# A change to a kernel

A Trainium2 kernel in Tile. Each change is traced through the code before it is run; then its result is given, and at the end why.

## The inputs

From the reference program:

~~~python
D_MODEL = 2048
BATCH = 1
SEQ = 512
DEPTH = 1
CTX_LEN = 256
GRID_W = 64
HEAD_DIM = 128
DA_HEADS = 8
DA_HALF = HEAD_DIM // 2
MLA_HEADS = 8
MLA_NOPE = 128
MLA_ROPE = 64
MLA_V = 128
Q_RANK = 384
KV_RANK = 256
ROPE_DIM = 64
ROPE_BASE = 10000.0
D_FF = 5632
CONV_W = 3
N_MOD = 6
EPS = 1e-6
Q_BLOCK = 128
DA_WIDTH = DA_HEADS * HEAD_DIM
MLA_WIDTH = MLA_HEADS * MLA_V
MIX_WIDTH = DA_WIDTH + MLA_WIDTH
MLA_QK = MLA_NOPE + MLA_ROPE
IN_WIDTH = 3 * DA_WIDTH + Q_RANK + KV_RANK + MLA_ROPE
DA_SCALE = 1.0 / math.sqrt(DA_HALF)
MLA_SCALE = 1.0 / math.sqrt(MLA_QK)
kernel_name = "hybrid_diffattn_mla_convffn_dit_layer"
_drawn_inputs = setup_inputs
def setup_inputs(seed: int = 0) -> dict:
    key = jax.random.key(seed)
    ks = jax.random.split(key, 24)
    f32 = jnp.float32
    def nrm(k, shape, fan_in, gain=1.0):
        return (gain * fan_in ** -0.5) * jax.random.normal(k, shape, f32)
    def gain(k, shape):
        return 1.0 + 0.05 * jax.random.normal(k, shape, f32)
    L = DEPTH
    return {
        "x": jax.random.normal(ks[0], (BATCH, SEQ, D_MODEL), f32),
        "c": jax.random.normal(ks[1], (BATCH, D_MODEL), f32),
        "ctx": jax.random.normal(ks[2], (BATCH, CTX_LEN, D_MODEL), f32),
        "c_ctx": jax.random.normal(ks[3], (D_MODEL,), f32),
        "w_ada": nrm(ks[4], (L, D_MODEL, N_MOD * D_MODEL), D_MODEL, 0.5),
        "b_ada": 0.02 * jax.random.normal(ks[5], (L, N_MOD * D_MODEL), f32),
        "norm1_w": gain(ks[6], (L, D_MODEL)),
        "w_in": nrm(ks[7], (L, D_MODEL, IN_WIDTH), D_MODEL),
        "q_norm_w": gain(ks[8], (L, Q_RANK)),
        "kv_norm_w": gain(ks[9], (L, KV_RANK)),
        "w_uq": nrm(ks[10], (L, Q_RANK, MLA_HEADS * MLA_QK), Q_RANK),
        "w_ukv": nrm(ks[11], (L, KV_RANK, MLA_HEADS * (MLA_NOPE + MLA_V)), KV_RANK),
        "lambda_q1": 0.1 * jax.random.normal(ks[12], (L, DA_HALF), f32),
        "lambda_k1": 0.1 * jax.random.normal(ks[13], (L, DA_HALF), f32),
        "lambda_q2": 0.1 * jax.random.normal(ks[14], (L, DA_HALF), f32),
        "lambda_k2": 0.1 * jax.random.normal(ks[15], (L, DA_HALF), f32),
        "subln_w": gain(ks[16], (L, HEAD_DIM)),
        "w_o": nrm(ks[17], (L, MIX_WIDTH, D_MODEL), MIX_WIDTH),
        "norm2_w": gain(ks[18], (L, D_MODEL)),
        "w_up": nrm(ks[19], (L, D_MODEL, 2 * D_FF), D_MODEL),
        "conv_w": nrm(ks[20], (L, CONV_W, D_FF), CONV_W),
        "conv_b": 0.02 * jax.random.normal(ks[21], (L, D_FF), f32),
        "w_down": nrm(ks[22], (L, D_FF, D_MODEL), D_FF),
        "final_w": gain(ks[23], (D_MODEL,)),
    }
def setup_inputs(seed=0):
    import zlib
    import numpy as np
    out = dict(_drawn_inputs(seed))
    spreads = {}
    factors = {'norm1_w': 8.0,
     'q_norm_w': 8.0,
     'kv_norm_w': 8.0,
     'w_uq': 3.329,
     'lambda_q1': 7.862,
     'lambda_k1': 3.184,
     'lambda_q2': 64.0,
     'lambda_k2': 7.039,
     'subln_w': 6.104,
     'norm2_w': 3.615,
     'conv_b': 8.0}
    for name, (base, spread) in spreads.items():
        noise = np.random.default_rng([zlib.crc32(name.encode()), seed]).standard_normal(out[name].shape)
        drawn = base * np.exp(spread * noise) if base else spread * noise
        out[name] = __import__('jax').numpy.asarray(drawn.astype(out[name].dtype))
    for name, factor in factors.items():
        out[name] = (out[name] * factor).astype(out[name].dtype)
    return out
~~~

## The kernel

This version passes the check below.

~~~python
import math
from contextlib import ExitStack
import concourse.bass as bass
import concourse.tile as tile
from concourse import mybir
from concourse.masks import make_identity
from concourse._compat import with_exitstack
F32 = mybir.dt.float32
F32R = mybir.dt.float32r
BF16 = mybir.dt.bfloat16
AF = mybir.ActivationFunctionType
ALU = mybir.AluOpType
AX = mybir.AxisListType
PSUM = bass.MemoryType.PSUM
P = 128
D = 2048
KT = D // P
T = 512
C = 256
TT = T + C
GRID_W = 64
NH = 8
QR, KVR = 384, 256
DFF = 5632
NFT = DFF // P
EPS = 1e-6
LAMBDA_INIT = 0.2
DA_SCALE = 1.0 / math.sqrt(64)
MLA_SCALE = 1.0 / math.sqrt(192)
NKEY = TT // P
NQT = T // P
FC = 4
NFC = NFT // FC
NPRE = 2
_SMALL = [("b_ada", 96), ("n1", 16), ("n2", 16), ("fw", 16), ("qn", 3), ("kvn", 2), ("sub", 1),
          ("cw", 3 * NFT), ("cb", NFT), ("lam", 256), ("cc", 2 * KT)]
OFF = {}
_o = 0
for _n, _w in _SMALL:
    OFF[_n] = _o
    _o += _w
NSMALL = _o
@with_exitstack
def layer_kernel(ctx: ExitStack, tc: tile.TileContext, small, rope, c_row, cc_row, x_t, ctx_t, ada, ada_k,
                 w_g0, w_f, w_v, w_uqn, w_uqr, w_ukv, w_o, w_up0, w_up, w_dn, out_t):
    nc = tc.nc
    pe, ve, sc, gp = nc.tensor, nc.vector, nc.scalar, nc.gpsimd
    cst = ctx.enter_context(tc.tile_pool(name="cst", bufs=1))
    dram = ctx.enter_context(tc.tile_pool(name="dram", bufs=1, space=bass.MemoryType.DRAM))
    ps_s = ctx.enter_context(tc.tile_pool(name="ps_s", bufs=2, space=PSUM))
    ps_b = tc.alloc_tile_pool(name="ps_b", bufs=4, space=PSUM)
    wp = ctx.enter_context(tc.tile_pool(name="wp", bufs=3))
    n = [0]
    def nm(s):
        n[0] += 1
        return f"{s}{n[0]}"
    def s_tile():
        return ps_s.tile([P, 1024], F32, tag="s", name=nm("s"))
    def b_tile(tag="b", bufs=4):
        return ps_b.tile([P, 512], F32, tag=tag, name=nm(tag), bufs=bufs)
    def split(dst_h, dst_l, src, scale=None):
        if scale is None:
            sc.copy(dst_h, src)
            ve.tensor_tensor(dst_l, src, dst_h.bitcast(F32), op=ALU.subtract)
        else:
            sc.mul(dst_h, src, scale)
            ve.scalar_tensor_tensor(out=dst_l, in0=src, scalar=scale, in1=dst_h.bitcast(F32),
                                    op0=ALU.mult, op1=ALU.subtract)
    def wblock(src, cols=1024):
        raw = wp.tile([P, 1024], F32, tag="wr", name=nm("wr"))
        nc.sync.dma_start(raw[:, :cols], src)
        hi = wp.tile([P, 1024], F32R, tag="wh", name=nm("wh"))
        lo = wp.tile([P, 1024], F32R, tag="wl", name=nm("wl"))
        split(hi[:, :cols], lo[:, :cols], raw[:, :cols])
        return hi, lo
    def split_tiles(pool, tags, shape, bufs, src, scale=None):
        hl = [pool.tile(shape, F32R, tag=g, name=nm(g), bufs=bufs) for g in tags]
        split(hl[0], hl[1], src, scale)
        return hl
    def mm3(out, st, mv, start, stop, skip=False):
        kw = {"skip_group_check": True} if skip else {}
        pe.matmul(out, st[0], mv[0], start=start, stop=False, **kw)
        pe.matmul(out, st[0], mv[1], start=False, stop=False, **kw)
        pe.matmul(out, st[1], mv[0], start=False, stop=stop, **kw)
    sm = ctx.enter_context(tc.tile_pool(name="sm", bufs=1))
    smt = cst.tile([P, NSMALL], F32, name="smt")
    nc.sync.dma_start(smt, small)
    def col(name, j=0):
        o = OFF[name] + j
        return smt[:, o:o + 1]
    ropet = cst.tile([P, 2, T], F32, name="ropet")
    ident = cst.tile([P, P], F32, name="ident")
    make_identity(nc, ident)
    ones32 = cst.tile([P, P], F32, name="ones32")
    ve.memset(ones32, 1.0)
    epst = cst.tile([P, 1], F32, name="epst")
    ve.memset(epst, EPS)
    modx = cst.tile([P, 96], F32, name="modx")
    modc = cst.tile([P, 16], F32, name="modc")
    a1 = cst.tile([P, 2 * KT], F32, name="a1")
    b1 = cst.tile([P, KT], F32, name="b1")
    a2 = cst.tile([P, KT], F32, name="a2")
    neglam = cst.tile([P, 1], F32, name="neglam")
    subs = cst.tile([P, 1], F32, name="subs")
    silu_c = dram.tile([1, D], F32, name="silu_c")
    q0_d = dram.tile([2, P, T], F32, name="q0_d")
    cq_d = [dram.tile([2, P, T], F32, name=f"cq_d{i}") for i in range(3)]
    ckv_d = [dram.tile([2, P, TT], F32, name=f"ckv_d{i}") for i in range(2)]
    o_d = [dram.tile([P, T], F32, name=f"o_d{h}") for h in range(NH)]
    kr_d = dram.tile([2, P, TT], F32, name="kr_d")
    k_d = [dram.tile([2, P, TT], F32, name=f"k_d{h}") for h in range(NH)]
    v_d = [dram.tile([4, P, 2, NKEY, P], F32, name=f"v_d{i}") for i in range(2)]
    def apply_rope(out, ps, tmp):
        t2 = tmp()
        ve.tensor_tensor(out, ps, ropet[:, 0, :], op=ALU.mult)
        ve.stream_shuffle(t2, ps, mask=[i ^ 16 for i in range(32)])
        ve.tensor_tensor(t2, t2, ropet[:, 1, :], op=ALU.mult)
        ve.tensor_tensor(out, out, t2, op=ALU.add)
    def exp_ln_tables():
        tc.keep_in_program_order(sc.preload_act_table_set("natural_log_exp_and_others"))
    def rstd(out, ssq, dim, t1, t2):
        sc.activation(out, ssq, AF.Ln, bias=epst, scale=1.0 / dim)
        sc.activation(out, out, AF.Exp, scale=-0.5)
        ve.tensor_scalar(out=t1, in0=ssq, scalar1=1.0 / dim, scalar2=EPS, op0=ALU.mult, op1=ALU.add)
        ve.scalar_tensor_tensor(out=t2, in0=out, scalar=-0.5, in1=out, op0=ALU.mult, op1=ALU.mult)
        ve.tensor_tensor(t2, t2, t1, op=ALU.mult)
        ve.scalar_tensor_tensor(out=out, in0=t2, scalar=1.5, in1=out, op0=ALU.add, op1=ALU.mult)
    def gemv(pool, j, srcs, bufs=2):
        w = pool.tile([P, D], F32, tag="ada", name=nm("ada"), bufs=bufs)
        nc.sync.dma_start(w, ada[j])
        for i, (vec, dst) in enumerate(srcs):
            junk = w if i == len(srcs) - 1 else pool.tile([P, D], BF16, tag="junk", name=nm("junk"), bufs=1)
            ve.tensor_tensor_reduce(out=junk, in0=w, in1=vec, op0=ALU.mult, op1=ALU.add, scale=1.0,
                                    scalar=col("b_ada", j), accum_out=dst[:, j:j + 1])
    ap_ = tc.alloc_tile_pool(name="ap", bufs=32, side="right")
    def a2k(dt=F32):
        return ap_.tile([P, 512], dt, tag="a2k", name=nm("a2k"))
    hcp = tc.alloc_tile_pool(name="hcp", bufs=17)
    def c2k(dt=F32):
        return hcp.tile([P, 512], dt, tag="c2k", name=nm("c2k"))
    st = tc.alloc_tile_pool(name="st", bufs=1, reuse_waits="tile")
    cb = st.tile([P, D], F32, name="cb")
    ccb = st.tile([P, D], F32, name="ccb")
    ccol = smt[:, OFF["cc"]:OFF["cc"] + 2 * KT]
    sc.activation(ccol, ccol, AF.Silu)
    ve.tensor_scalar(out=b1, in0=smt[:, OFF["b_ada"] + 16:OFF["b_ada"] + 32], scalar1=1.0, scalar2=None, op0=ALU.add)
    sqs = st.tile([P, TT], F32, name="sqs")
    g0b = [b_tile() for _ in range(4)]
    acc = g0b[3]
    xs, cs = [], []
    def load_x(kt):
        xt = a2k()
        nc.sync.dma_start(xt, x_t[kt])
        xs.append(xt)
        if kt % 2 == 0:
            ct = c2k()
            nc.sync.dma_start(ct, ctx_t[kt // 2])
            cs.append(ct)
        sq = sqs if kt == 0 else st.tile([P, TT], F32, tag="h", name=nm("sq"), bufs=2)
        sc.square(sq[:, :T], xt)
        sc.square(sq[:, T:], cs[-1][:, (kt % 2) * C:(kt % 2 + 1) * C])
        if kt:
            ve.tensor_tensor(sqs, sqs, sq, op=ALU.add)
    def modulation(g):
        for i in range(2):
            gemv(st, 2 * g + i, [(cb, modx), (ccb, modc)])
        for hf in range(2):
            wk = st.tile([P, 8, 2 * P], F32, tag="adak", name=nm("adak"), bufs=2)
            nc.sync.dma_start(wk, ada_k[g, hf])
            for j in range(8):
                kt = hf * 8 + j
                pe.matmul(acc[:2, :2 * P], ccol[:, 2 * kt:2 * kt + 2], wk[:, j], start=kt == 0, stop=kt == KT - 1)
        row = st.tile([P, TT], F32, tag="h", name=nm("row"), bufs=2)[:2, :2 * P]
        sc.copy(row, acc[:2, :2 * P])
        for i in range(2):
            kt = 2 * g + i
            o = 2 * P + 2 * i
            pe.transpose(acc[:, o:o + 2], row[:, i * P:(i + 1) * P], ident[:2, :2])
            ve.tensor_scalar(out=a1[:, 2 * kt:2 * kt + 2], in0=acc[:, o:o + 2], scalar1=b1[:, kt:kt + 1],
                             scalar2=col("n1", kt), op0=ALU.add, op1=ALU.mult)
    for kt in range(KT):
        load_x(kt)
    for row, wide in ((c_row, cb), (cc_row, ccb)):
        nc.sync.dma_start(wide[0:1], row)
        sc.activation(wide[0:1], wide[0:1], AF.Silu)
        if wide is cb:
            nc.sync.dma_start(silu_c, cb[0:1])
        for j in range(0, D, 512):
            t = b_tile()
            pe.matmul(t, ones32[0:1], wide[0:1, j:j + 512], start=True, stop=True)
            sc.copy(wide[:, j:j + 512], t)
    ssq = s_tile()
    for c0, c1 in ((0, T), (T, TT)):
        pe.matmul(ssq[:, c0:c1], ones32, sqs[:, c0:c1], start=True, stop=True)
    exp_ln_tables()
    rinv = st.tile([P, TT], F32, name="rinv")
    nt2 = st.tile([P, TT], F32, tag="h", name="nt2", bufs=2)
    with tc.high_priority():
        rstd(rinv, ssq[:, :TT], D, sqs, nt2)
    for g in range(NPRE):
        modulation(g)
    nc.sync.dma_start(ropet, rope)
    lt = cst.tile([P, 64], F32, name="lt")
    ls = cst.tile([P, 2], F32, name="ls")
    for i in range(2):
        o = OFF["lam"] + 128 * i
        ve.tensor_tensor_reduce(out=lt, in0=smt[:, o:o + 64], in1=smt[:, o + 64:o + 128], op0=ALU.mult,
                                op1=ALU.add, scale=1.0, scalar=0.0, accum_out=ls[:, i:i + 1])
    tc.keep_in_program_order(sc.activation(ls, ls, AF.Exp))
    ve.tensor_tensor(neglam, ls[:, 1:2], ls[:, 0:1], op=ALU.subtract)
    ve.tensor_scalar(out=neglam, in0=neglam, scalar1=-LAMBDA_INIT, scalar2=None, op0=ALU.add)
    ve.tensor_scalar(out=subs, in0=col("sub"), scalar1=1.0 - LAMBDA_INIT, scalar2=None, op0=ALU.mult)
    hx, hc = [], []
    g0s = [s_tile(), s_tile()]
    lat0 = [g0s[0][:, :512], g0s[0][:, 512:], g0s[1][:, :512], g0s[1][:, 512:], g0b[0]]
    ctx0 = [g0b[1][:, :C], g0b[1][:, C:], g0b[2][:, :C], g0b[2][:, C:]]
    for kt in range(KT):
        with tc.high_priority():
            xt = xs[kt]
            ve.tensor_tensor(xt, xt, rinv[:, :T], op=ALU.mult)
            h = st.tile([P, TT], F32, tag="h", name=nm("h"), bufs=2)
            sc.activation(h[:, :T], xt, AF.Identity, scale=a1[:, 2 * kt:2 * kt + 1], bias=modx[:, kt:kt + 1])
            hh, hl = a2k(F32R), a2k(F32R)
            split(hh, hl, h[:, :T])
            hx.append((hh, hl))
            ct = cs[kt // 2][:, (kt % 2) * C:(kt % 2 + 1) * C]
            if kt % 2 == 0:
                chh, chl = c2k(F32R), c2k(F32R)
            o = (kt % 2) * C
            ve.tensor_tensor(ct, ct, rinv[:, T:], op=ALU.mult)
            sc.activation(h[:, T:], ct, AF.Identity, scale=a1[:, 2 * kt + 1:2 * kt + 2], bias=modc[:, kt:kt + 1])
            split(chh[:, o:o + C], chl[:, o:o + C], h[:, T:])
            hc.append((chh[:, o:o + C], chl[:, o:o + C]))
            wh, wl = wblock(w_g0[kt], 640)
        for f in range(5):
            w = (wh[:, f * P:(f + 1) * P], wl[:, f * P:(f + 1) * P])
            mm3(lat0[f], w, hx[kt], kt == 0, kt == KT - 1)
            if f < 4:
                mm3(ctx0[f], w, hc[kt], kt == 0 and f % 2 == 0, kt == KT - 1, skip=True)
        if kt % 2 == 0 and kt // 2 + NPRE < KT // 2:
            modulation(kt // 2 + NPRE)
    st.release()
    kv = tc.alloc_tile_pool(name="kv", bufs=1, reuse_waits="tile")
    cb = kv.tile([P, D], F32, name="cb1")
    nc.sync.dma_start(cb, silu_c.to_broadcast([P, D]))
    gv = iter([64 + i for i in range(16)] + [48 + i for i in range(16)])
    def next_gemv(pool, count):
        for _ in range(count):
            j = next(gv, None)
            if j is not None:
                gemv(pool, j, [(cb, modx)])
    lo, hi = slice(0, 64), slice(64, 128)
    def rtmp():
        return kv.tile([P, T], F32, tag="rt", name=nm("rt"), bufs=2)
    def keys(dst, lat, co):
        k = rtmp()
        apply_rope(k, lat, rtmp)
        kh, kl = (kv.tile([P, TT], F32R, tag=g, name=nm(g), bufs=2) for g in ("kh", "kl"))
        split(kh[:, :T], kl[:, :T], k)
        split(kh[:, T:], kl[:, T:], co)
        put(dst, (kh, kl))
    def put(dst, hl):
        for i in range(2):
            nc.sync.dma_start(dst[i], hl[i].bitcast(F32))
    def stacked_queries(pool, q, scale, bufs=2):
        qs = [pool.tile([P, T], F32R, tag=f"qs{i}", name=nm("qs"), bufs=bufs) for i in range(2)]
        for i, (r, o) in enumerate(((lo, hi), (hi, lo))):
            sc.mul(qs[i][r], q[r], scale)
            ve.scalar_tensor_tensor(out=qs[i][o], in0=q[r], scalar=scale, in1=qs[i][r].bitcast(F32),
                                    op0=ALU.mult, op1=ALU.subtract)
        return qs
    def latent_norm(tiles, width, dim, wname, dst):
        s = s_tile()
        cuts = [(0, T)] if width == T else [(0, T), (T, width)]
        for i, t in enumerate(tiles):
            q = kv.tile([P, TT], F32, tag="nq", name=nm("nq"), bufs=1)
            sc.square(q[:, :width], t)
            for c0, c1 in cuts:
                pe.matmul(s[:, c0:c1], ones32, q[:, c0:c1], start=i == 0, stop=i == len(tiles) - 1)
        r, t1 = (kv.tile([P, TT], F32, tag=g, name=nm(g), bufs=1) for g in ("nr", "n1"))
        t2 = kv.tile([P, TT], F32, tag="nq", name=nm("n2"), bufs=1)
        rstd(r[:, :width], s[:, :width], dim, t1[:, :width], t2[:, :width])
        for i, t in enumerate(tiles):
            ve.scalar_tensor_tensor(out=t, in0=t, scalar=col(wname, i), in1=r[:, :width], op0=ALU.mult, op1=ALU.mult)
            hl = [kv.tile([P, TT], F32R, tag=g, name=nm(g), bufs=2)[:, :width] for g in ("kh", "kl")]
            split(hl[0], hl[1], t)
            put(dst[i], hl)
    ckv = []
    for i in range(2):
        t = kv.tile([P, TT], F32, tag="lt", name=nm("ckv"), bufs=3)
        sc.copy(t[:, :T], lat0[i])
        sc.copy(t[:, T:], ctx0[i])
        ckv.append(t)
    keys(k_d[0], lat0[2], ctx0[2])
    keys(k_d[1], lat0[3], ctx0[3])
    q = rtmp()
    apply_rope(q, lat0[4], rtmp)
    put(q0_d, stacked_queries(kv, q, DA_SCALE, 1))
    def feature(f, lat, ctxo):
        for hf in range(2):
            wh, wl = wblock(w_f[f, hf])
            for j in range(8):
                kt = hf * 8 + j
                w = (wh[:, j * P:(j + 1) * P], wl[:, j * P:(j + 1) * P])
                mm3(lat, w, hx[kt], kt == 0, kt == KT - 1)
                if ctxo is not None:
                    mm3(ctxo, w, hc[kt], kt == 0, kt == KT - 1)
    latent_norm(ckv, TT, KVR, "kvn", ckv_d)
    for f in range(7):
        lat, co = b_tile(), s_tile()
        feature(f, lat, co[:, :C])
        keys(k_d[f + 2] if f < 6 else kr_d, lat, co[:, :C])
        next_gemv(kv, 3)
    cq = []
    for i in range(3):
        lat = b_tile()
        feature(14 + i, lat, None)
        t = kv.tile([P, TT], F32, tag="lt", name=nm("cq"), bufs=3)[:, :T]
        sc.copy(t, lat)
        cq.append(t)
        next_gemv(kv, 2)
    latent_norm(cq, T, QR, "qn", cq_d)
    for half in range(2):
        s0, s1, b0, b1_ = s_tile(), s_tile(), b_tile(), b_tile()
        vo = [s0[:, :512], s0[:, 512:], s1[:, :512], s1[:, 512:], b0, b1_]
        for kb in range(8):
            wh, wl = wblock(w_v[half, kb])
            for j in range(2):
                kt = kb * 2 + j
                w = (wh[:, j * 512:(j + 1) * 512], wl[:, j * 512:(j + 1) * 512])
                for t in range(NKEY):
                    src, o = (hx[kt], t * P) if t < 4 else (hc[kt], (t - 4) * P)
                    mm3(vo[t], (src[0][:, o:o + P], src[1][:, o:o + P]), w, kt == 0, kt == KT - 1)
            next_gemv(kv, 1)
        for t in range(NKEY):
            for i, g in enumerate(split_tiles(kv, ("kh", "kl"), [P, 4, P], 2, vo[t].rearrange("p (h d) -> p h d", h=4))):
                nc.sync.dma_start(v_d[half][:, :, i, t].rearrange("h p d -> p h d"), g.bitcast(F32))
    kv.release()
    hcp.release()
    ps_b.release()
    ps_b = tc.alloc_tile_pool(name="ps_a", bufs=1, space=PSUM)
    def scores_softmax(mms, pool, tag, bufs, l):
        s = s_tile()
        for c0, c1 in ((0, T), (T, TT)):
            for i, (a, b) in enumerate(mms):
                pe.matmul(s[:, c0:c1], a, b[:, c0:c1], start=i == 0, stop=i == len(mms) - 1)
        m = sm.tile([P, 1], F32, tag="m", name=nm("m"), bufs=4)
        ve.tensor_reduce(out=m, in_=s[:, :TT], axis=AX.X, op=ALU.max, negate=True)
        p = pool.tile([P, TT], F32, tag=tag, name=nm(tag), bufs=bufs)
        sc.activation(p, s[:, :TT], AF.Exp, bias=m, accum_out=l)
        return p
    def weighted_values(pool, ws, v, dst, last=False):
        po = b_tile("po", 1)
        for kt in range(NKEY):
            pt = b_tile("f", 2) if last and kt % 3 else b_tile("pt", 1)
            for qt in range(NQT):
                pe.transpose(pt[:, qt * P:(qt + 1) * P], ws[qt][:, kt * P:(kt + 1) * P], ident)
            wth, wtl = split_tiles(pool, ("wth", "wtl"), [P, T], 2, pt)
            mm3(po, v(kt), (wth, wtl), kt == 0, kt == NKEY - 1)
        sc.copy(dst, po)
    da = tc.alloc_tile_pool(name="da", bufs=1, reuse_waits="tile")
    def da_rtmp():
        return da.tile([P, T], F32, tag="rt", name=nm("rt"), bufs=2)
    def da_queries(h):
        if h == 0:
            qs = [da.tile([P, T], F32R, tag=f"qs{i}", name=nm("qs"), bufs=2) for i in range(2)]
            for i in range(2):
                nc.sync.dma_start(qs[i].bitcast(F32), q0_d[i])
            return qs
        lat = b_tile("f", 2)
        feature(6 + h, lat, None)
        q = da_rtmp()
        apply_rope(q, lat, da_rtmp)
        return stacked_queries(da, q, DA_SCALE)
    def da_head(h, qs):
        ks = da.tile([P, 2, TT], F32R, tag="ks", name=nm("ks"), bufs=2)
        kl = da.tile([P, TT], F32R, tag="kl", name=nm("kl"), bufs=2)
        for r in (lo, hi):
            nc.sync.dma_start(ks[r].bitcast(F32), k_d[h][0].rearrange("(i p) n -> p i n", i=2))
        nc.sync.dma_start(kl.bitcast(F32), k_d[h][1])
        v = da.tile([P, 2, NKEY, P], F32R, tag="v", name=nm("v"), bufs=2)
        nc.sync.dma_start(v.bitcast(F32), v_d[h // 4][h % 4])
        ws = []
        for qt in range(NQT):
            c = slice(qt * P, (qt + 1) * P)
            l = sm.tile([P, 2], F32, tag="l", name=nm("l"), bufs=4)
            ps = [scores_softmax([(qs[i][:, c], ks[:, i]), (qs[i][r, c], kl[r])], da, f"p{i}", (8, 3)[i], l[:, i:i + 1])
                  for i, r in enumerate((lo, hi))]
            rl = sm.tile([P, 2], F32, tag="rl", name=nm("rl"), bufs=4)
            ve.reciprocal(rl, l)
            gp.tensor_scalar(out=ps[1], in0=ps[1], scalar1=rl[:, 1:2], scalar2=neglam, op0=ALU.mult, op1=ALU.mult)
            ve.scalar_tensor_tensor(out=ps[0], in0=ps[0], scalar=rl[:, 0:1], in1=ps[1], op0=ALU.mult, op1=ALU.add)
            ws.append(ps[0])
        o = da.tile([P, T], F32, tag="o", name=nm("o"), bufs=2)
        weighted_values(da, ws, lambda kt: (v[:, 0, kt], v[:, 1, kt]), o)
        nc.sync.dma_start(o_d[h], o)
    for h in range(NH):
        da_head(h, da_queries(h))
    da.release()
    ap_.release()
    bp = ctx.enter_context(tc.tile_pool(name="bp", bufs=16))
    def b2k(dt=F32):
        return bp.tile([P, 512], dt, tag="b2k", name=nm("b2k"))
    oraw = [None] * 16
    mc = tc.alloc_tile_pool(name="mc", bufs=1, side="right", reuse_waits="tile")
    def latents(src, width):
        hl = [mc.tile([P, width], F32R, name=nm("cn")) for _ in range(2)]
        for i in range(2):
            nc.sync.dma_start(hl[i].bitcast(F32), src[i])
        return hl
    cqn = [latents(d, T) for d in cq_d]
    ckvn = [latents(d, TT) for d in ckv_d]
    krh, krl = latents(kr_d, TT)
    ml = tc.alloc_tile_pool(name="ml", bufs=1, side="right", reuse_waits="tile")
    def latent_pair(pr):
        wh, wl = wblock(w_uqr[pr], 384)
        po = b_tile("f", 2)
        for j in range(3):
            mm3(po, (wh[:, j * P:(j + 1) * P], wl[:, j * P:(j + 1) * P]), cqn[j], j == 0, j == 2)
        qr = ml.tile([P, T], F32, tag="qr", name=nm("qr"), bufs=1)
        apply_rope(qr, po, lambda: ml.tile([P, T], F32, tag="rt", name=nm("rt"), bufs=2))
        qs = stacked_queries(ml, qr, MLA_SCALE)
        qn, kn, vs = [], [], []
        qw = wblock(w_uqn[pr], 768)
        kw = wblock(w_ukv[pr])
        def queries_keys(i):
            po = b_tile("f", 2)
            for j in range(3):
                o = i * 384 + j * P
                mm3(po, [w[:, o:o + P] for w in qw], cqn[j], j == 0, j == 2)
            qn.append(split_tiles(ml, ("qnh", "qnl"), [P, T], 2, po, MLA_SCALE))
            t = [ml.tile([P, TT], F32R, tag=g, name=nm(g), bufs=2) for g in ("knh", "knl")]
            for c0, c1 in ((0, T), (T, TT)):
                po = b_tile("f", 2)[:, :c1 - c0]
                for j in range(2):
                    o = i * 256 + j * P
                    mm3(po, [w[:, o:o + P] for w in kw], [c[:, c0:c1] for c in ckvn[j]], j == 0, j == 1)
                split(t[0][:, c0:c1], t[1][:, c0:c1], po)
            kn.append(t)
        queries_keys(0)
        for t in range(NKEY):
            po = b_tile("f", 2)[:, :256]
            for j in range(2):
                o = 512 + j * 256
                mm3(po, [c[:, t * P:(t + 1) * P] for c in ckvn[j]], [w[:, o:o + 256] for w in kw], j == 0, j == 1)
            vs.append(split_tiles(ml, ("mvh", "mvl"), [P, 256], 12, po))
        queries_keys(1)
        return qs, qn, kn, vs
    def sub_norm(h):
        q, rs, t1, t2 = (ml.tile([P, T], F32, tag=g, name=nm(g), bufs=1) for g in ("sq", "sr", "s1", "s2"))
        oraw[h] = b2k()
        nc.sync.dma_start(oraw[h], o_d[h])
        sc.square(q, oraw[h])
        po = b_tile("f", 2)
        pe.matmul(po, ones32, q, start=True, stop=True)
        rstd(rs, po, P, t1, t2)
        ve.scalar_tensor_tensor(out=oraw[h], in0=oraw[h], scalar=subs, in1=rs, op0=ALU.mult, op1=ALU.mult)
    nxt = latent_pair(0)
    for h in range(NH):
        i = h % 2
        if i == 0:
            qs, qn, kn, vs = nxt
        r = slice(64 * i, 64 * i + 64)
        ws = []
        for qt in range(NQT):
            c = slice(qt * P, (qt + 1) * P)
            l = sm.tile([P, 1], F32, tag="ml", name=nm("ml"), bufs=4)
            p = scores_softmax([(qn[i][0][:, c], kn[i][0]), (qn[i][0][:, c], kn[i][1]), (qn[i][1][:, c], kn[i][0]),
                                (qs[i][:, c], krh), (qs[i][r, c], krl[r])], ml, "w", 8, l)
            ve.reciprocal(l, l)
            ve.tensor_scalar(out=p, in0=p, scalar1=l, scalar2=None, op0=ALU.mult)
            ws.append(p)
        if i == 0 and h + 2 < NH:
            nxt = latent_pair(h // 2 + 1)
        sub_norm(h)
        oraw[8 + h] = b2k()
        weighted_values(ml, ws, lambda kt: [v[:, i * P:(i + 1) * P] for v in vs[kt]], oraw[8 + h], h == NH - 1)
    ml.release()
    mc.release()
    ps_b.release()
    ps_b = ctx.enter_context(tc.tile_pool(name="ps_c", bufs=4, space=PSUM))
    ap_ = tc.alloc_tile_pool(name="ap2", bufs=32, side="right", reuse_waits="tile")
    wo = tc.alloc_tile_pool(name="wo", bufs=1, reuse_waits="tile")
    cb = wo.tile([P, D], F32, name="cb2")
    nc.sync.dma_start(cb, silu_c.to_broadcast([P, D]))
    osp = []
    for h in range(16):
        hl = a2k(F32R), a2k(F32R)
        split(hl[0], hl[1], oraw[h])
        osp.append(hl)
    def add_square(pool, ss, x, first):
        if first:
            sc.square(ss, x)
        else:
            q = pool.tile([P, T], F32, tag="sq", name=nm("sq"), bufs=2)[:, :x.shape[1]]
            sc.square(q, x)
            gp.tensor_tensor(out=ss, in0=ss, in1=q, op=ALU.add)
    def token_norm(pool, ss, last):
        n = ss.shape[1]
        po = b_tile()[:, :n]
        pe.matmul(po, ones32, ss, start=True, stop=False)
        for i, x in enumerate(last):
            q = pool.tile([P, T], F32, tag="sq", name=nm("sq"), bufs=2)[:, :n]
            sc.square(q, x)
            pe.matmul(po, ones32, q, start=False, stop=i == len(last) - 1)
        r, t1, t2 = (pool.tile([P, T], F32, tag=g, name=nm(g), bufs=1)[:, :n] for g in ("nr", "n1", "n2"))
        rstd(r, po, D, t1, t2)
        return r
    x1, ss = [], wo.tile([P, T], F32, name="ss")
    gv = iter([32 + i for i in range(16)])
    for g in range(4):
        if g % 2:
            outs = [b_tile() for _ in range(4)]
        else:
            s0, s1 = s_tile(), s_tile()
            outs = [s0[:, :512], s0[:, 512:], s1[:, :512], s1[:, 512:]]
        for kb in range(8):
            next_gemv(wo, 2)
            wh, wl = wblock(w_o[g, kb])
            order = [(j, i) for j in range(2) for i in range(4)]
            for j, i in sorted(order, key=lambda t: t[1]) if kb == 7 else order:
                kt, o = kb * 2 + j, j * 512 + i * P
                mm3(outs[i], (wh[:, o:o + P], wl[:, o:o + P]), osp[kt], kt == 0, kt == 15)
        for i in range(4):
            dt = g * 4 + i
            xr = wo.tile([P, T], F32, tag="xr", name=nm("xr"), bufs=3)
            nc.sync.dma_start(xr, x_t[dt])
            x = b2k()
            ve.scalar_tensor_tensor(out=x, in0=outs[i], scalar=modx[:, 32 + dt:33 + dt], in1=xr,
                                    op0=ALU.mult, op1=ALU.add)
            x1.append(x)
            if g < 3:
                add_square(wo, ss, x, dt == 0)
    for dt in range(KT):
        ve.scalar_tensor_tensor(out=a2[:, dt:dt + 1], in0=modx[:, 64 + dt:65 + dt], scalar=1.0,
                                in1=col("n2", dt), op0=ALU.add, op1=ALU.mult)
    r = token_norm(wo, ss, x1[12:])
    hx = []
    for dt in range(KT):
        t = wo.tile([P, T], F32, tag="xr", name=nm("xn"), bufs=3)
        ve.tensor_tensor(t, x1[dt], r, op=ALU.mult)
        h = wo.tile([P, T], F32, tag="h", name=nm("h"), bufs=2)
        sc.activation(h, t, AF.Identity, scale=a2[:, dt:dt + 1], bias=modx[:, 48 + dt:49 + dt])
        hl = a2k(F32R), a2k(F32R)
        split(hl[0], hl[1], h)
        hx.append(hl)
    wo.release()
    ff = tc.alloc_tile_pool(name="ff", bufs=1, reuse_waits="tile")
    cb = ff.tile([P, D], F32, name="cb3")
    nc.sync.dma_start(cb, silu_c.to_broadcast([P, D]))
    def first_pair():
        ss_ = [s_tile(), s_tile()]
        for kb in range(8):
            wh, wl = wblock(w_up0[kb])
            for j in range(2):
                kt = kb * 2 + j
                for i in range(4):
                    o = j * 512 + i * P
                    mm3(ss_[i // 2][:, (i % 2) * 512:(i % 2 + 1) * 512], (wh[:, o:o + P], wl[:, o:o + P]), hx[kt],
                        kt == 0, kt == KT - 1)
        return [activate(ft, s) for ft, s in enumerate(ss_)]
    def up(ft):
        s = s_tile()
        for i in range(2):
            o = s[:, i * 512:(i + 1) * 512]
            for hf in range(2):
                wh, wl = wblock(w_up[ft - 2, i, hf])
                for j in range(8):
                    kt = hf * 8 + j
                    mm3(o, (wh[:, j * P:(j + 1) * P], wl[:, j * P:(j + 1) * P]), hx[kt], kt == 0, kt == KT - 1)
        return activate(ft, s)
    def activate(ft, s):
        g, u = s[:, :512], s[:, 512:]
        t = ff.tile([P, T], F32, tag="t", name=nm("t"), bufs=2)
        sc.activation(t, g, AF.Identity, scale=col("cw", NFT + ft), bias=col("cb", ft))
        ve.scalar_tensor_tensor(out=t[:, 1:], in0=g[:, :T - 1], scalar=col("cw", ft), in1=t[:, 1:],
                                op0=ALU.mult, op1=ALU.add)
        ve.scalar_tensor_tensor(out=t[:, :T - 1], in0=g[:, 1:], scalar=col("cw", 2 * NFT + ft), in1=t[:, :T - 1],
                                op0=ALU.mult, op1=ALU.add)
        sc.activation(t, t, AF.Silu)
        a = ff.tile([P, T], F32, tag="sq", name=nm("a"), bufs=2)
        ve.tensor_tensor(a, t, u, op=ALU.mult)
        hl = [ff.tile([P, T], F32R, tag=g_, name=nm(g_), bufs=6) for g_ in ("ah", "al")]
        split(hl[0], hl[1], a)
        return hl
    def down(c, acts, ts=slice(0, T), then=None):
        for dp in range(8):
            wh, wl = wblock(w_dn[c, dp])
            for i in range(2):
                dt = dp * 2 + i
                po = b_tile()[:, :ts.stop - ts.start]
                for f in range(FC):
                    o = f * 256 + i * P
                    mm3(po, (wh[:, o:o + P], wl[:, o:o + P]), [a[:, ts] for a in acts[f]], f == 0, f == FC - 1)
                ve.scalar_tensor_tensor(out=x1[dt][:, ts], in0=po, scalar=modx[:, 80 + dt:81 + dt],
                                        in1=x1[dt][:, ts], op0=ALU.mult, op1=ALU.add)
                if then:
                    then(dt)
    for i in range(16):
        gemv(ff, 80 + i, [(cb, modx)])
    acts = first_pair() + [up(ft) for ft in range(2, FC)]
    for c in range(1, NFC):
        nxt = [up(c * FC + f) for f in range(FC)]
        down(c - 1, acts)
        acts = nxt
    norms = []
    for th in range(2):
        ts = slice(th * 256, (th + 1) * 256)
        ss = ff.tile([P, 256], F32, tag="ss", name=nm("ss"), bufs=2)
        down(NFC - 1, acts, ts, lambda dt: add_square(ff, ss, x1[dt][:, ts], dt == 0) if dt < 12 else None)
        norms.append(ss)
    exp_ln_tables()
    for th in range(2):
        ts = slice(th * 256, (th + 1) * 256)
        r = token_norm(ff, norms[th], [x[:, ts] for x in x1[12:]])
        for dt in range(KT):
            y = a2k()[:, :256]
            ve.scalar_tensor_tensor(out=y, in0=x1[dt][:, ts], scalar=col("fw", dt), in1=r, op0=ALU.mult, op1=ALU.mult)
            nc.sync.dma_start(out_t[dt][:, ts], y)
    ff.release()
    ap_.release()
def _rope_tables(np):
    rows = T // GRID_W
    inv = np.float32(10000.0) ** (-np.arange(16, dtype=np.float32) / np.float32(16))
    row = np.repeat(np.arange(rows), GRID_W).astype(np.float32)
    colp = np.tile(np.arange(GRID_W), rows).astype(np.float32)
    out = np.zeros((P, 2, T), np.float32)
    for p in range(P):
        ang = (row if p % 64 < 32 else colp) * inv[p % 16]
        out[p, 0] = np.cos(ang)
        out[p, 1] = np.sin(ang) * (-1 if p % 32 < 16 else 1)
    return out
def _layout(np, i):
    c = np.ascontiguousarray
    cols = lambda v: v.reshape(-1, P).T
    small = [cols(i["b_ada"][0]), cols(i["norm1_w"][0]), cols(i["norm2_w"][0]), cols(i["final_w"]),
             cols(i["q_norm_w"][0]), cols(i["kv_norm_w"][0]), cols(i["subln_w"][0]),
             np.concatenate([cols(i["conv_w"][0][j]) for j in range(3)], 1), cols(i["conv_b"][0])]
    lam = np.concatenate([i[f"lambda_{n}"][0] for n in ("q1", "k1", "q2", "k2")])
    small.append(np.broadcast_to(lam, (P, 256)))
    small.append(np.stack([cols(i["c"][0]), cols(i["c_ctx"])], 2).reshape(P, 2 * KT))
    w_in = i["w_in"][0]
    q, k, v = (w_in[:, j * 1024:(j + 1) * 1024] for j in range(3))
    cqw, ckvw, krw = w_in[:, 3072:3456], w_in[:, 3456:3712], w_in[:, 3712:]
    g0 = np.concatenate([ckvw, k[:, :256], q[:, :128]], 1)
    feats = np.concatenate([k[:, 256:], krw, krw, q[:, 128:], cqw], 1)
    def stationary(w):
        n = w.shape[1] // P
        return c(w.reshape(2, 8, P, n, P).transpose(3, 0, 2, 1, 4).reshape(n, 2, P, 1024))
    uq = i["w_uq"][0].reshape(3, P, NH, 192)
    uqn = uq[..., :128].reshape(3, P, 4, 2, P).transpose(2, 1, 3, 0, 4).reshape(4, P, 768)
    uqr = uq[..., 128:].reshape(3, P, 4, 128).transpose(2, 1, 0, 3).reshape(4, P, 384)
    ukv = i["w_ukv"][0].reshape(2, P, NH, 256)
    ukn = ukv[..., :128].reshape(2, P, 4, 2, P).transpose(2, 1, 3, 0, 4).reshape(4, P, 512)
    uv = ukv[..., 128:].reshape(2, P, 4, 256).transpose(2, 1, 0, 3).reshape(4, P, 512)
    w_up = i["w_up"][0].reshape(2, 8, P, 2, NFT, P)
    w_up0 = w_up[..., :2, :].reshape(8, 2, P, 2, 2, P).transpose(0, 2, 1, 4, 3, 5).reshape(8, P, 1024)
    w_up = w_up[..., 2:, :].transpose(4, 3, 0, 2, 1, 5).reshape(NFT - 2, 2, 2, P, 1024)
    w_dn = i["w_down"][0].reshape(NFC, FC, P, 8, 256).transpose(0, 3, 2, 1, 4).reshape(NFC, 8, P, 1024)
    return {
        "small": c(np.concatenate(small, 1)),
        "rope": _rope_tables(np),
        "c_row": c(i["c"].reshape(1, D)),
        "cc_row": c(i["c_ctx"].reshape(1, D)),
        "x_t": c(i["x"][0].T).reshape(KT, P, T),
        "ctx_t": c(i["ctx"][0].T.reshape(8, 2, P, C).transpose(0, 2, 1, 3)).reshape(8, P, 2 * C),
        "ada": c(i["w_ada"][0].T).reshape(96, P, D),
        "ada_k": c(i["w_ada"][0][:, D:2 * D].reshape(2, 8, P, 8, 2 * P).transpose(3, 0, 2, 1, 4)),
        "w_g0": c(g0.reshape(KT, P, 640)),
        "w_f": stationary(feats),
        "w_v": c(v.reshape(8, 2, P, 2, 512).transpose(3, 0, 2, 1, 4)).reshape(2, 8, P, 1024),
        "w_uqn": c(uqn), "w_uqr": c(uqr), "w_ukv": c(np.concatenate([ukn, uv], 2)),
        "w_o": c(i["w_o"][0].reshape(8, 2, P, 4, 512).transpose(3, 0, 2, 1, 4)).reshape(4, 8, P, 1024),
        "w_up0": c(w_up0), "w_up": c(w_up), "w_dn": c(w_dn),
    }
def kernel(**inputs):
    import numpy as np
    import concourse.bacc as bacc
    from concourse.bass_utils import run_bass_kernel_spmd
    arrays = _layout(np, {k: np.asarray(v) for k, v in inputs.items()})
    nc = bacc.Bacc("TRN2", target_bir_lowering=False, num_devices=1)
    args = {k: nc.dram_tensor(f"in_{k}", a.shape, mybir.dt.from_np(a.dtype), kind="ExternalInput").ap()
            for k, a in arrays.items()}
    out = nc.dram_tensor("out_t", (KT, P, T), F32, kind="ExternalOutput").ap()
    with tile.TileContext(nc) as tc:
        layer_kernel(tc, out_t=out, **args)
    r = run_bass_kernel_spmd(nc, [{f"in_{k}": a for k, a in arrays.items()}], core_ids=[0])
    y = r.results[0]["out_t"]
    return np.ascontiguousarray(y.reshape(D, T).T).reshape(1, T, D)
~~~

## The check

Each version is built for the chip and then run in the instruction-level simulator with its race detector on. The run must end, and the outputs must be finite and agree with the reference within bounds. A version can fail by a data race, a semaphore race, a deadlock, NaN or inf, wrong values, a read of memory that it has not written, or a refusal by the build. The simulator fills memory that was never written with NaN and refuses most reads of bytes that still belong to an earlier tile. Tile gives a tile its slot at its first write; tiles of one tag take their slots in the order in which the code first writes them, while other ready work may be reordered; a deadlock over slots is found when the kernel is built.

## Change 1, to the kernel above

~~~diff
--- before.py
+++ after.py
@@ -180,6 +180,43 @@
                              scalar2=col("n1", kt), op0=ALU.add, op1=ALU.mult)
     for kt in range(KT):
         load_x(kt)
+    ve.tensor_scalar(out=b1, in0=smt[:, OFF["b_ada"] + 16:OFF["b_ada"] + 32], scalar1=1.0, scalar2=None, op0=ALU.add)
+    sqs = st.tile([P, TT], F32, name="sqs")
+    g0b = [b_tile() for _ in range(4)]
+    acc = g0b[3]
+    xs, cs = [], []
+    def load_x(kt):
+        xt = a2k()
+        nc.sync.dma_start(xt, x_t[kt])
+        xs.append(xt)
+        if kt % 2 == 0:
+            ct = c2k()
+            nc.sync.dma_start(ct, ctx_t[kt // 2])
+            cs.append(ct)
+        sq = sqs if kt == 0 else st.tile([P, TT], F32, tag="h", name=nm("sq"), bufs=2)
+        sc.square(sq[:, :T], xt)
+        sc.square(sq[:, T:], cs[-1][:, (kt % 2) * C:(kt % 2 + 1) * C])
+        if kt:
+            ve.tensor_tensor(sqs, sqs, sq, op=ALU.add)
+    def modulation(g):
+        for i in range(2):
+            gemv(st, 2 * g + i, [(cb, modx), (ccb, modc)])
+        for hf in range(2):
+            wk = st.tile([P, 8, 2 * P], F32, tag="adak", name=nm("adak"), bufs=2)
+            nc.sync.dma_start(wk, ada_k[g, hf])
+            for j in range(8):
+                kt = hf * 8 + j
+                pe.matmul(acc[:2, :2 * P], ccol[:, 2 * kt:2 * kt + 2], wk[:, j], start=kt == 0, stop=kt == KT - 1)
+        row = st.tile([P, TT], F32, tag="h", name=nm("row"), bufs=2)[:2, :2 * P]
+        sc.copy(row, acc[:2, :2 * P])
+        for i in range(2):
+            kt = 2 * g + i
+            o = 2 * P + 2 * i
+            pe.transpose(acc[:, o:o + 2], row[:, i * P:(i + 1) * P], ident[:2, :2])
+            ve.tensor_scalar(out=a1[:, 2 * kt:2 * kt + 2], in0=acc[:, o:o + 2], scalar1=b1[:, kt:kt + 1],
+                             scalar2=col("n1", kt), op0=ALU.add, op1=ALU.mult)
+    for kt in range(KT):
+        load_x(kt)
     for row, wide in ((c_row, cb), (cc_row, ccb)):
         nc.sync.dma_start(wide[0:1], row)
         sc.activation(wide[0:1], wide[0:1], AF.Silu)
@@ -215,22 +252,21 @@
     lat0 = [g0s[0][:, :512], g0s[0][:, 512:], g0s[1][:, :512], g0s[1][:, 512:], g0b[0]]
     ctx0 = [g0b[1][:, :C], g0b[1][:, C:], g0b[2][:, :C], g0b[2][:, C:]]
     for kt in range(KT):
+        ct = cs[kt // 2][:, (kt % 2) * C:(kt % 2 + 1) * C]
+        if kt % 2 == 0:
+            chh, chl = c2k(F32R), c2k(F32R)
+        o = (kt % 2) * C
+        hx.append((a2k(F32R), a2k(F32R)))
+        hc.append((chh[:, o:o + C], chl[:, o:o + C]))
         with tc.high_priority():
-            xt = xs[kt]
-            ve.tensor_tensor(xt, xt, rinv[:, :T], op=ALU.mult)
             h = st.tile([P, TT], F32, tag="h", name=nm("h"), bufs=2)
-            sc.activation(h[:, :T], xt, AF.Identity, scale=a1[:, 2 * kt:2 * kt + 1], bias=modx[:, kt:kt + 1])
-            hh, hl = a2k(F32R), a2k(F32R)
-            split(hh, hl, h[:, :T])
-            hx.append((hh, hl))
-            ct = cs[kt // 2][:, (kt % 2) * C:(kt % 2 + 1) * C]
-            if kt % 2 == 0:
-                chh, chl = c2k(F32R), c2k(F32R)
-            o = (kt % 2) * C
-            ve.tensor_tensor(ct, ct, rinv[:, T:], op=ALU.mult)
-            sc.activation(h[:, T:], ct, AF.Identity, scale=a1[:, 2 * kt + 1:2 * kt + 2], bias=modc[:, kt:kt + 1])
-            split(chh[:, o:o + C], chl[:, o:o + C], h[:, T:])
-            hc.append((chh[:, o:o + C], chl[:, o:o + C]))
+            for i, (x, c, m, (hh, hl)) in enumerate(((xs[kt], slice(0, T), modx, hx[kt]),
+                                                     (ct, slice(T, TT), modc, hc[kt]))):
+                b, t, r = m[:, kt:kt + 1], h[:, c], rinv[:, c]
+                ve.scalar_tensor_tensor(out=t, in0=x, scalar=a1[:, 2 * kt + i:2 * kt + i + 1], in1=r,
+                                        op0=ALU.mult, op1=ALU.mult)
+                sc.activation(hh, t, AF.Identity, bias=b)
+                ve.scalar_tensor_tensor(out=hl, in0=t, scalar=b, in1=hh.bitcast(F32), op0=ALU.add, op1=ALU.subtract)
             wh, wl = wblock(w_g0[kt], 640)
         for f in range(5):
             w = (wh[:, f * P:(f + 1) * P], wl[:, f * P:(f + 1) * P])
~~~

### Trace

1. The diff, in order.
 - Hunk 1 re-runs, after the first `load_x` loop: the write of `b1`; `sqs = st.tile(..., name="sqs")`; `g0b` (four `b_tile()`, PSUM tag "b", bufs 4); `acc`; `xs, cs = [], []`; the defs of `load_x` and `modulation`; and the loop of 16 `load_x` calls. It touches tags a2k (32 slots), c2k (17), "h" (2) and sqs (1).
 - Hunk 2 moves the `a2k`/`c2k` calls for `hx`, `hc` ahead of the priority block. It replaces the in-place multiply by `rinv`, the affine activation and `split` with three instructions per stream: a VectorE product into `h`, an Identity activation straight into the F32R high part, and a VectorE add-subtract into the low part.

2. Python names. `load_x` and `modulation` read `sqs`, `acc`, `xs`, `cs` as closure variables. The first loop ends before they are rebound, so it uses the first objects; the second loop uses the second. `lat0`, `ctx0`, `acc` and the `ssq` matmuls come later and all take the second objects. The new loop variables `x, c, m, b, t, r, hh, hl, i`: does one shadow something a closure needs? The closures want `st`, `cb`, `ccb`, `n`, `ps_b`, `ap_`, `hx`, `hc`; none is overwritten. `o` is set before use and `modulation` has its own. `C` is capital and untouched. No name is lost.

3. Does the second "sqs" overlap the first? It has the default tag in a bufs=1 pool. The twelve live `mc.tile(..., name=nm("cn"))` latents in a bufs=1 pool show that an untagged tile takes its tag from its name, so both `sqs` share one slot. The first tile's last access is the kt=15 `ve.tensor_tensor(sqs, sqs, sq, op=ALU.add)`. The second's first write is `sc.square(sq[:, :T], xt)` at kt=0 of the second loop, and it waits for that release. Nothing in the first loop waits on the second, so no cycle arises. The sum starts afresh: kt=0 squares into both `[:, :T]` and `[:, T:]`, covering 768 columns, so the statistic is not doubled. A repeated name matches the tag-sharing rule for loop tiles, where default names repeat.

4. Slots of a2k. First load: 16 tiles, each dead after its square. Second load: 16 more, total 32, so all fit without waiting. In the main loop hh and hl of kt=0 need slots from the dead first 16. At kt=8, 16 hx tiles plus xs[8..15] are live, 24, and after the product reads xs[8] there are 23 plus 2. At kt=15: 30 hx tiles and xs[15]; the product `ve.scalar_tensor_tensor(out=t, in0=x, ...)` is the last reader of xs[15], and only then is `hh` written, then `hl`: 32. The early `a2k()` calls take no slot, since a slot comes at first write, and hh precedes hl in both code orders. The count closes exactly.

5. Slots of c2k. First load 8, dead after two squares each; second load 8; total 16 of 17. chh at kt=0 is the seventeenth, and chl takes a dead first-load slot. At kt=14: 14 older chh/chl, cs[7] still needed by kt=15, plus 2 makes 17. At kt=15 no new tile is taken. Each `ct` is read by the product before the activation writes `chh`. This closes, with no spare slot at kt=14.

6. PSUM tag "b". The first four `g0b` tiles are never written, and the first `modulation` is never called; a tile without a first write takes no slot. The eight broadcast tiles `t`, then acc, then g0b[0..2] follow as in the old sequence. Four slots hold the second g0b set. No bank is claimed twice.

7. Tag "h", two slots. First loop kt=1..15, second loop kt=1..15, then nt2, row, row, h0, row, h1, h2, row and so on. Each square tile dies at its add; each h dies at the ctx low-part write of its own kt. Can h(kt) wait on something behind it? Its writes need a1 columns 2kt and 2kt+1, written by `modulation(kt//2)`. For kt=4 that is modulation(2), issued at the end of kt=0; for kt=14, modulation(7), issued at kt=10. Producers precede consumers, and the former first write of h had the same a1 input. No deadlock.

8. Operands of the new instructions. The product: out `h[:, 0:512]` or `h[:, 512:768]`, in0 [128,512] or [128,256], scalar a1[:, 2kt+i] as [128,1], in1 `rinv` over the same columns. All are SBUF, F32, starting at partition 0, so the Trainium skill's warning about two VectorE SBUF inputs starting in different quadrants does not apply. Activation: Identity, scale left at its default, bias [128,1] from modx or modc, out F32R. `sc.mul` into F32R in the passing code already rounds on that engine, so the matmul still gets a rounded operand. Low part: in0 t, scalar b, in1 `hh.bitcast(F32)`, out F32R; two tensor inputs, both in SBUF at partition 0. Legal.

9. Values. Old: h = (x·rinv)·a1 + bias, hi = round(h), lo = h − hi. New: t = x·a1·rinv, hi = round(t+b), lo = (t+b) − hi. The Trainium skill gives ScalarE as one fp32 multiply-add, so with scale 1 it forms fp32 t+b before the output rounding; VectorE computes in fp32 and its add rounds to the same. Lo therefore still completes hi. Only the factor order and the fp32 roundings change. Column pairing: i=0 takes a1 column 2kt with modx, i=1 takes 2kt+1 with modc, as before. For ctx at kt odd, o=256 and chh is the tile made at the preceding even kt, so both halves are written.

10. Is the unscaled x missed later? `xs` and `cs` are no longer multiplied in place. Their later readers: none; the residual reloads `x_t[dt]`, and ctx is used through `hc` only. `rinv` is read, not written.

11. Ordering and unwritten bytes. Cross-engine hops are VectorE t → ScalarE hh → VectorE hl, each through tiles whose accesses Tile tracks; partial tiles (chh halves) are disjoint column ranges. modx[:, kt] and modc[:, kt] come from `gemv` accum_out of the same modulation group as a1. The repeated `b1` write has no reader between the two and the same input; the Silu over `ccol` lies before the copied region, so it is applied once. The removed instructions take away only waits on accesses that are gone.

12. Weighing. The duplicated block costs repeated loads but rebinds everything consistently, and the rewritten loop is algebraically equal. The riskiest new access is hl at kt=15, which needs the thirty-second a2k slot; it closes because the product, xs[15]'s last reader, precedes hh. What remains is how the builder treats four never-written tiles and a repeated name, which the printed rules allow. The forecast is a pass.

Verdict before the run: it passes the check (chance of passing: 85 in 100).

### Result

The version passed the check.

## Why change 1 passed

A near version deadlocked:

~~~text
DeadlockException: Deadlock detected!
Tile a2k246_1333 (needed by I-1336, InstTensorScalarPtr from kernel.py::267) is waiting for a slot of tag 'a2k' of pool 'ap' (bufs=32); all of that tag's slots are held by a2k114_487, a2k115_488, a2k126_564, a2k127_565, a2k133_607, a2k134_608, a2k145_684, a2k146_685, a2k152_727, a2k153_728, a2k164_804, a2k165_805, a2k171_847, a2k172_848, a2k183_924, a2k184_925, a2k190_967, a2k191_968, a2k202_1044, a2k203_1045, a2k209_1087, a2k210_1088, a2k221_1164, a2k222_1165, a2k228_1207, a2k229_1208, a2k233_1248, a2k234_1249, a2k240_1291, a2k241_1292, a2k245_1332, a2k85_355.
[cut]
~~~

From that version to this one:

~~~diff
--- before.py
+++ after.py
@@ -260,10 +260,12 @@
         hc.append((chh[:, o:o + C], chl[:, o:o + C]))
         with tc.high_priority():
-            for i, (x, r, m, (hh, hl)) in enumerate(((xs[kt], rinv[:, :T], modx, hx[kt]), (ct, rinv[:, T:], modc, hc[kt]))):
-                b = m[:, kt:kt + 1]
-                ve.scalar_tensor_tensor(out=x, in0=x, scalar=a1[:, 2 * kt + i:2 * kt + i + 1], in1=r,
+            h = st.tile([P, TT], F32, tag="h", name=nm("h"), bufs=2)
+            for i, (x, c, m, (hh, hl)) in enumerate(((xs[kt], slice(0, T), modx, hx[kt]),
+                                                     (ct, slice(T, TT), modc, hc[kt]))):
+                b, t, r = m[:, kt:kt + 1], h[:, c], rinv[:, c]
+                ve.scalar_tensor_tensor(out=t, in0=x, scalar=a1[:, 2 * kt + i:2 * kt + i + 1], in1=r,
                                         op0=ALU.mult, op1=ALU.mult)
-                sc.activation(hh, x, AF.Identity, bias=b)
-                ve.scalar_tensor_tensor(out=hl, in0=x, scalar=b, in1=hh.bitcast(F32), op0=ALU.add, op1=ALU.subtract)
+                sc.activation(hh, t, AF.Identity, bias=b)
+                ve.scalar_tensor_tensor(out=hl, in0=t, scalar=b, in1=hh.bitcast(F32), op0=ALU.add, op1=ALU.subtract)
             wh, wl = wblock(w_g0[kt], 640)
         for f in range(5):
~~~

The tightest place is tag `a2k` at kt=15. Thirty `hx` tiles and the last x tile hold 31 of its 32 slots, so the high and low parts both fit only if x is released before the low part is first written.

The passing code ensures this with `ve.scalar_tensor_tensor(out=t, in0=x, ...)`, where `t` is `h[:, c]` in tag "h". That product is x's last reader: `hh` and `hl`, both computed from `t`, then take the one free slot and the slot x gave up.

The near version wrote `out=x`, and its low part read `in0=x`. x therefore stayed live until the very instruction that needed the slot. The message shows this: a2k246_1333 waits while 32 tiles hold the tag, namely thirty older `hx` tiles, a2k245_1332 (likely `hh` of kt=15) and a2k85_355 (likely `xs[15]`). None can be freed: the feature matmuls still read the `hx` tiles, the waiting instruction reads the last two.

The first load's 16 tiles end at their squares, so they add nothing here. That a slot is taken at first write comes from the check's text; that it is held until the tile's last accessor is not stated there, but the message's list of holders fits it. Tile found the cycle while building, so no program existed to reach a chip.

The trace in hindsight. The forecast was right. Step 4 decided it: "30 hx tiles and xs[15]", then the product as "the last reader of xs[15]", then `hh`, then `hl`, 32 in all. That is exactly where the near version stopped, one slot short. Step 3's claim that an untagged tile takes its tag from its name was an inference from the twelve latents, and step 12 left open the four never-written PSUM tiles and the repeated name; the pass settles that the build accepts both.

To carry over. When a rewrite replaces a scratch tile with an in-place input, or the reverse, in a loop that fills its tag to the last slot, count the final trip and check that the input's last reader comes before the first write of the last output tile.
